# A change to a kernel

A Trainium2 kernel in raw Bass. Each change is traced through the code before it is run; then its result is given, and at the end why.

## The inputs

From the reference program:

~~~python
D_MODEL = 1024
BATCH = 1
SEQ = 1024
DEPTH = 1
CHUNK = 64
HEAD_DIM = 64
A_HEADS = 8
A_KV_HEADS = 2
A_GROUP = A_HEADS // A_KV_HEADS
WINDOW = 128
WINDOW_CHUNKS = WINDOW // CHUNK
BAND = WINDOW_CHUNKS * CHUNK
B_HEADS = 4
B_V_DIM = 2 * HEAD_DIM
Q_BLOCK = 128
A_Q = A_HEADS * HEAD_DIM
A_KV = A_KV_HEADS * HEAD_DIM
B_QK = B_HEADS * 2 * HEAD_DIM
B_V = B_HEADS * B_V_DIM
D_MIX = A_Q + B_V
D_IN = A_Q + 2 * A_KV + 2 * B_QK + B_V
SPLITS = [A_Q, A_Q + A_KV, A_Q + 2 * A_KV, A_Q + 2 * A_KV + B_QK, A_Q + 2 * A_KV + 2 * B_QK]
N_BUCKETS = 32
MAX_DISTANCE = 128
D_FF = 2816
CONV_WIDTH = 3
D_PLE = 256
NEG_INF = -1e30
EPS = 1e-6
kernel_name = 'hybrid_swa_sink_diffattn_convffn_block'
_drawn_inputs = setup_inputs
def setup_inputs(seed: int = 0) -> dict:
    key = jax.random.key(seed)
    ks = jax.random.split(key, 20)
    f32 = jnp.float32
    nrm = lambda k, shp, sc: jax.random.normal(k, shp, f32) * sc
    return {
        'x': nrm(ks[0], (BATCH, SEQ, D_MODEL), 1.0),
        'p': nrm(ks[1], (DEPTH, BATCH, SEQ, D_PLE), 1.0),
        'w_in': nrm(ks[2], (DEPTH, D_MODEL, D_IN), D_MODEL ** -0.5),
        'w_out': nrm(ks[3], (DEPTH, D_MIX, D_MODEL), D_MIX ** -0.5),
        'sinks': nrm(ks[4], (DEPTH, A_HEADS), 0.5),
        'lambda_q': nrm(ks[5], (DEPTH, 2, HEAD_DIM), 0.1),
        'lambda_k': nrm(ks[6], (DEPTH, 2, HEAD_DIM), 0.1),
        'subln_gain': 1.0 + nrm(ks[7], (DEPTH, B_V_DIM), 0.02),
        'rel_bias': nrm(ks[8], (N_BUCKETS, A_HEADS + B_HEADS), 0.5),
        'norm_mix': 1.0 + nrm(ks[9], (DEPTH, D_MODEL), 0.02),
        'norm_ffn': 1.0 + nrm(ks[10], (DEPTH, D_MODEL), 0.02),
        'norm_ple': 1.0 + nrm(ks[11], (DEPTH, D_MODEL), 0.02),
        'w_ffn_in': nrm(ks[12], (DEPTH, D_MODEL, 2 * D_FF), D_MODEL ** -0.5),
        'conv_w': nrm(ks[13], (DEPTH, CONV_WIDTH, D_FF), CONV_WIDTH ** -0.5),
        'conv_b': nrm(ks[14], (DEPTH, D_FF), 0.01),
        'w_ffn_out': nrm(ks[15], (DEPTH, D_FF, D_MODEL), D_FF ** -0.5),
        'w_ple': nrm(ks[16], (DEPTH, D_PLE, D_MODEL), D_PLE ** -0.5),
        'w_ple_gate': nrm(ks[17], (DEPTH, D_MODEL, D_MODEL), D_MODEL ** -0.5),
        'norm_final': 1.0 + nrm(ks[18], (D_MODEL,), 0.02),
    }
def setup_inputs(seed=0):
    import zlib
    import numpy as np
    out = dict(_drawn_inputs(seed))
    spreads = {}
    factors = {'sinks': 64.0,
     'subln_gain': 5.159,
     'norm_mix': 2.819,
     'norm_ffn': 4.352,
     'norm_ple': 64.0,
     'conv_b': 25.338,
     'norm_final': 8.444}
    for name, (base, spread) in spreads.items():
        noise = np.random.default_rng([zlib.crc32(name.encode()), seed]).standard_normal(out[name].shape)
        drawn = base * np.exp(spread * noise) if base else spread * noise
        out[name] = __import__('jax').numpy.asarray(drawn.astype(out[name].dtype))
    for name, factor in factors.items():
        out[name] = (out[name] * factor).astype(out[name].dtype)
    return out
~~~

## The kernel

This version passes the check below. Parts that the changes do not touch are left out, as marked.

~~~python
import math
from contextlib import ExitStack
import numpy as np
import concourse.bass as bass
from concourse import mybir
F32 = mybir.dt.float32
F32R = mybir.dt.float32r
ALU = mybir.AluOpType
ACT = mybir.ActivationFunctionType
AX = mybir.AxisListType
P = 128
D = 1024
SEQ = 1024
KD = D // P
NT = SEQ // P
CHUNK = 64
NCH = SEQ // CHUNK
HD = 64
AH, AKV, BH = 8, 2, 4
# ... lines 20 to 22 left out
DPLE = 256
KP = DPLE // P
# ... lines 25 to 29 left out
HALF = 512
# ... lines 31 to 36 left out
SPLIT3 = ((0, 0), (0, 1), (1, 0))
# ... lines 38 to 48 left out
def build(nc, x, p, w_in, w_out, sinks, lambda_q, lambda_k, subln_gain, rel_bias, norm_mix, norm_ffn,
# ... lines 50 to 61 left out
    first = ExitStack()
    act_t = sb(first, "act_t", [P, 2, KD, SEQ], F32R)
    first.close()
    act_f = sb(ctx, "act_f", [P, 2 * KD * SEQ])
    ident = sb(ctx, "ident", [P, P])
    cols = sb(ctx, "cols", [P, 4 * NF])
    stat = sb(ctx, "stat", [P, 64])
    ps = ctx.enter_context(nc.psum_tensor("ps", [P, 8, HALF], F32))
# ... lines 70 to 95 left out
    e_t = sb(attn, "e_t", [P, 2, 2, SEQ])
    a_t = sb(attn, "a_t", [P, 2, SEQ], F32R)
# ... lines 98 to 114 left out
    wbuf = sb(late, "wbuf", [P, 16 * D], F32R)
    xs = sb(late, "xs", [P, 2, D])
    g_ffn = sb(late, "g_ffn", [P, D])
    a_buf = sb(late, "a_buf", [P, D + 8])
    conv = sb(late, "conv", [P, D])
    gel = sb(late, "gel", [P, D])
# ... lines 121 to 124 left out
    hx = sb(other, "hx", [P, NT, D], F32R)
    wbuf_f = sb(other, "wbuf_f", [P, 16 * D])
# ... lines 127 to 129 left out
    def bits(ap):
        return ap.bitcast(F32)
    def wo(k, part):
        if k < 2:
            return act_t[:, part, 2 + k, :]
        at = {4: (0, 1), 5: (2, 3), 6: (4, 5), 2: (11, 12), 3: (13, 14), 7: (10, 15)}[k][part] * D
        return wbuf[:, at:at + D]
    HALF_X = slice(0, HALF), slice(HALF, SEQ)
# ... lines 138 to 167 left out
    NPROD = len(order)
    nth = {o: i for i, o in enumerate(order)}
    NQ = NF // 2
    NSTEP = 7 * NQ
# ... lines 172 to 188 left out
             ((0, 1), (1, 1)), ((1, 1), (1, 0)), ((1, 0),))
    added = np.cumsum([4 * len(x) for x in QUADS]).tolist()
# ... lines 191 to 198 stand in the diff
        return raw[:, s % 4 // 2, HALF_X[s % 2]]
    O_TILE = (0, 4, 1, 5, 2, 6, 3, 7)
    turn_no = {(1, 0): 1, (2, 0): 2, (3, 0): 3, (1, 1): 4, (4, 0): 5, (2, 1): 6, (3, 1): 7, (1, 2): 8, (4, 1): 9,
               (2, 2): 10, (3, 2): 11, (1, 3): 12, (4, 2): 13, (2, 3): 14, (3, 3): 15, (4, 3): 16}
# ... lines 203 to 214 stand in the diff
    a_scores a_logits a_exp a_probs a_turned a_thi a_tlo a_pv a_ohi a_olo
# ... lines 216 to 222 stand in the diff
    S = type("S", (), sems)
# ... lines 224 to 229 stand in the diff
    tiles = [[(KA0, P)]]
    for s in range(2):
# ... lines 232 to 236 left out
    NTILE = len(tiles)
    NUNIT = 2 * NTILE
    FIRST_UNITS = 7
    w_count = np.cumsum([16 * len(t) for t in tiles]).tolist()
    NA, NBS = 2 * NT, BH * NT
# ... lines 242 to 246 left out
    def turned_with(n):
# ... lines 248 to 250 left out
        return tuple(m for m in ms if 0 <= m < NBS)
    def y_bank(n, m):
# ... lines 253 to 270 stand in the diff
        hh, i = m // NT, m % NT
        if m < VIA_DRAM:
            return mst[:, m % 2, part, 0:P]
        return act_t[:, part, 4 + hh, i * P:(i + 1) * P]
# ... lines 275 to 278 left out
    def tile_dst(j, half, part):
        sl = slice(HALF * half, HALF * (half + 1))
# ... lines 281 to 299 left out
    def row(v, n):
        return bass.AP(v.tensor, v.offset, [[0, P], [1, n]])
    block = ctx.enter_context(nc.Block())
    @block.sync
    def _(sp):
# ... lines 305 to 324 left out
        def load_w(j):
            if j == 0:
                sp.wait_ge(S.wv_lo, 3)
            else:
                sp.wait_ge(S.w_lo, j)
            at = 0
            for c, n in tiles[j]:
                sp.dma_start(w_raw[:, :, at:at + n], w_in_v[:, :, c:c + n]).then_inc(S.w_loaded, 16)
                at += n
# ... lines 334 to 344 left out
        sp.wait_ge(S.tr0, NT)
# ... lines 346 to 353 left out
        for s in range(2):
            for g in range(2):
                for hh in range(2):
                    sp.dma_start(bias_a[HD * hh:HD * hh + HD, s, g, :],
# ... lines 358 to 369 stand in the diff
            if n % 4 == 0:
                load_w(6 + n // 4)
            if n == NA - 1:
                load_w(10)
        def mix_a_back(kt, done):
            g, st = kt // 2, kt % 2
            for l in range(2):
                for e in range(2):
                    at = P * (2 * g + e)
# ... lines 379 to 385 left out
        def residual(t):
            sp.dma_start(h[:, t, :], x[t * P:(t + 1) * P, :]).then_inc(x_again[t], 16)
        def load_wo(j):
            k = WO_ORDER[j]
# ... lines 390 to 395 stand in the diff
            if n in (0, 4):
                load_w(11 + n // 4)
            if n == 10:
                sp.wait_ge(S.a_pv, NA)
# ... lines 400 to 423 stand in the diff
                sp.wait_ge(S.s4, f - 1)
                sp.wait_ge(S.s3, f - 1)
            sp.dma_start(w_tile(f, 0).rearrange("p (k n) -> p k n", k=KD), w_fi[:, :, f * P:(f + 1) * P]
# ... lines 427 to 433 left out
        def store_u(f):
            q = f // 2
            sp.wait_ge(S.u_ready, f + 1)
            if f % 2 == 0:
                if q >= 1:
                    sp.wait_ge(S.u_st, 112 * q)
                sp.dma_start(u_ops[0, q], u_buf(f)[:, 0:HALF]).then_inc(S.u_st, 16)
            else:
                sp.wait_ge(S.u_st, 112 * q + 16)
                sp.dma_start(u_ops[1, q], u_buf(f)[:, 0:HALF]).then_inc(S.u_st, 16)
                sp.dma_start(u_ops[6, q], u_buf(f)[:, HALF:SEQ]).then_inc(S.u_st, 16)
                sp.wait_ge(S.su, 4 * q + 1)
# ... lines 446 to 472 left out
        def load_b(n, q):
# ... lines 474 to 476 left out
            half = n % 2 if n <= 2 else n - 3
# ... lines 478 to 495 left out
        sp.wait_ge(S.prod, nth[5, NF - 1] + 1)
# ... lines 497 to 500 left out
        for s in range(8, NSTEP):
# ... lines 502 to 505 left out
            if s == 9:
                sp.wait_ge(S.prod, nth[3, NF - 1] + 1)
# ... lines 508 to 511 left out
            if 10 <= s <= 13:
# ... lines 513 to 519 stand in the diff
                sp.wait_ge(S.u_st, 112 * NQ)
            for q in range(NQ):
                if s == 16 + 3 * q // 2:
# ... lines 523 to 531 stand in the diff
                    sp.wait_ge(S.op_lo, NPROD + 2 * 5 * NQ)
# ... lines 533 to 547 stand in the diff
        for t in range(NT):
            sp.wait_ge(x_again[t], 48)
        sp.wait_ge(S.u_st, 112 * NQ)
        sp.wait_ge(b_stored[0], 16 * (VIA_DRAM // 2))
        sp.wait_ge(b_stored[1], 16 * (VIA_DRAM // 2))
    @block.gpsimd
    def _(pool):
        nc.gpsimd.memset(ident[:, :], 0.0).then_inc(S.pool_self, 1)
# ... lines 556 to 621 left out
        def su(f):
# ... lines 623 to 668 left out
    def _(act):
        def copy(dst, src, done, scale=1.0):
            nc.scalar.activation(dst, src, ACT.Copy, scale=scale).then_inc(done, 1)
# ... lines 672 to 716 left out
        def unit_hi(u):
            j, half = u // 2, u % 2
            act.wait_ge(S.unit_done, u + 1)
            copy(tile_dst(j, half, 0), unit_src(u), S.unit_hi, unit_scale(j) or 1.0)
# ... lines 721 to 730 stand in the diff
                split_w(next_w[0])
                next_w[0] += 1
        def b_exps(n):
# ... lines 734 to 738 left out
            for m in range(2):
                at = HALF * (1 + 2 * m)
                act.wait_ge(S.b_max, 2 * n + m + 1)
                nc.scalar.activation(e_t[:, pr, m, 0:w], psf[:, at:at + w], ACT.Exp, scale=-1.0,
                                     bias=small[:, o + 2 + m:o + 3 + m],
                                     accum_out=small[:, o + 8 + m:o + 9 + m]).then_inc(S.b_exp, 1)
        def wo_hi(x):
            act.wait_ge(raw_loaded[x % 3], 16 * (x // 3 + 1))
            if x == 0:
                act.wait_ge(S.unit_done, NUNIT)
            if x == 2:
                act.wait_ge(S.b_scores, 2 * (NBS - NT))
            if x == 4:
                act.wait_ge(S.b_scores, 2 * NBS)
            if x == 5:
                act.wait_ge(S.b_pv, NBS)
# ... lines 755 to 759 left out
        for n in range(NA + 3):
            o = 32 * (n % 2)
            if n >= 3:
# ... lines 763 to 766 left out
                copy(mst_a[0:HD, 0, :], ps[0:HD, 6 + m % 2, :], S.a_ohi)
# ... lines 768 to 773 stand in the diff
                for j in range(4):
# ... lines 775 to 782 left out
        def pending_w(n):
            part = b_fill(n - 1) if n >= 1 else None
            if part is not None and part % 2 == 1:
                after_unit(FIRST_UNITS + part // 2)
        for n in range(NBS + 5):
            if 2 <= n <= NBS + 1:
                act.wait_ge(S.b_turned, n - 1)
            for m in turned_with(n - 1):
                act.wait_ge(S.b_yturned, turned_with(n - 1)[-1] + 1)
                if 2 <= m < VIA_DRAM:
                    act.wait_ge(b_stored[m % 2], 16 * (m // 2))
                if m == VIA_DRAM:
                    act.wait_ge(S.unit_done, NUNIT)
# ... lines 796 to 815 left out
            for x in WO_SPLITS.get(n, ()):
                wo_hi(x)
            if 2 <= n < NBS:
                b_exps(n)
# ... lines 820 to 825 stand in the diff
                square(o_t[:, :], sq_out, stat[:, 16 + 3 * (m % 2):17 + 3 * (m % 2)], S.b_sq)
        def op_hi(k):
            if k < 2:
                act.wait_ge(S.oproj, 1)
            elif k < RING:
                act.wait_ge(S.oproj, NT)
            else:
                act.wait_ge(S.prod, user(k - RING) + 1)
# ... lines 834 to 958 left out
        def wg_split(r):
            if r == 0:
# ... lines 961 to 970 stand in the diff
                act.wait_ge(S.tr2, t)
            square(h[:, t, :], xs[:, 0, :], stat[:, 56 + t % 2:57 + t % 2], S.sq2)
# ... lines 973 to 982 stand in the diff
                gelu(NF - 1)
            for k in fills_after(NPROD + s):
                op_hi(k)
            if r == 5 and 1 <= q <= KD:
# ... lines 987 to 991 left out
                ple_norm(1)
# ... lines 993 to 1000 stand in the diff
            if t >= 1 and t + 2 < NT:
                ple_norm(t + 2)
            if t >= 1:
                act.wait_ge(S.h_new, t)
                square(h[:, t - 1, :], conv[:, :], stat[:, 58 + t % 2:59 + t % 2], S.sq3)
            if t < NT:
# ... lines 1007 to 1013 stand in the diff
        self_n = [0]
# ... lines 1015 to 1018 left out
        def low(dst, src, hi, done, scale=None):
            if scale is None:
                ins = nc.vector.tensor_tensor(dst, src, hi.bitcast(F32), ALU.subtract)
            else:
                ins = nc.vector.scalar_tensor_tensor(out=dst, in0=src, scalar=scale, in1=hi.bitcast(F32),
                                                     op0=ALU.mult, op1=ALU.subtract)
            if done is not None:
                ins.then_inc(done, 1)
            return ins
        def mean_eps(src, dst, width, done):
            nc.vector.tensor_scalar(dst, src, 1.0 / width, EPS, ALU.mult, ALU.add).then_inc(done, 1)
# ... lines 1030 to 1036 left out
        def x_lo0(t):
            dve.wait_ge(S.xhi0, t + 1)
            b = 2 * (t % 2)
            sl = slice(t * P, (t + 1) * P)
# ... lines 1041 to 1070 left out
        for j in range(2):
            nc.vector.tensor_tensor(lqk[:, j], lqk[:, j], lqk[:, 2 + j], ALU.mult).then_inc(S.dve_self, 1)
# ... lines 1073 to 1076 left out
        for e in range(2):
            rows = slice(HD * e, HD * e + HD)
# ... lines 1079 to 1081 left out
        nc.vector.tensor_scalar(sinkt[:, 4:8], sinkt[:, 0:4], -1.0, None, ALU.mult).then_inc(S.consts_ready, 1)
        def unit_lo(u):
            j, half = u // 2, u % 2
            dve.wait_ge(S.unit_hi, u + 1)
            low(tile_dst(j, half, 1), unit_src(u), tile_dst(j, half, 0), S.unit_lo,
                unit_scale(j))
        split_w(1)
        for u in range(FIRST_UNITS):
# ... lines 1090 to 1095 stand in the diff
                split_w(next_w[0])
                next_w[0] += 1
# ... lines 1098 to 1108 left out
        def b_diffs(m):
# ... lines 1110 to 1112 left out
            dve.wait_ge(S.b_exp, 2 * m + 2)
# ... lines 1114 to 1120 left out
            nc.vector.scalar_tensor_tensor(out=e_t[:, q, 0, 0:w], in0=e_t[:, q, 1, 0:w],
                                           scalar=small[:, c + 2:c + 3], in1=e_t[:, q, 0, 0:w],
                                           op0=ALU.mult, op1=ALU.add).then_inc(S.b_diff, 1)
        def b_logits(n):
# ... lines 1125 to 1128 left out
            for m in range(2):
                at = HALF * (1 + 2 * m)
# ... lines 1131 to 1134 left out
                nc.vector.tensor_tensor_reduce(
                    out=near, in0=near, in1=bias_b[:, hb, 2 * P - nw:2 * P], scale=1.0,
                    scalar=small[:, o + m:o + m + 1] if w > nw else HIGHEST, op0=ALU.add, op1=ALU.min,
                    accum_out=small[:, o + 2 + m:o + 3 + m]).then_inc(S.b_max, 1)
        def wo_low(x):
# ... lines 1140 to 1149 stand in the diff
                after_unit(FIRST_UNITS + part // 2)
        for n in range(NA + 3):
# ... lines 1152 to 1197 left out
        def pending_w(n):
            part = b_fill(n - 1) if n >= 1 else None
            if part is not None and part % 2 == 1:
                after_unit(FIRST_UNITS + part // 2)
        for n in range(NBS + 5):
# ... lines 1203 to 1215 left out
            part = b_fill(n)
# ... lines 1217 to 1250 left out
        def x_lo(g, j):
# ... lines 1252 to 1254 left out
            if g <= 2:
                sl = slice((j + 4 * (g - 1)) * P, (j + 4 * (g - 1) + 1) * P)
                low(act_t[:, 1, :, sl], src.rearrange("p b (k n) -> p (b k) n", k=4), act_t[:, 0, :, sl], S.xlo1)
            elif g == 3:
                dst = hx[:, :, :].rearrange("p (u j) n -> p u j n", u=2)[:, :, j, :]
                low(dst[:, :, HALF:D], src, dst[:, :, 0:HALF], S.xlo1)
# ... lines 1261 to 1267 stand in the diff
                x_lo(1, 0)
            if i >= 3 and i % 2 == 1:
# ... lines 1270 to 1273 left out
            dve.wait_ge(S.oproj, i + 1)
            nc.vector.tensor_tensor(h[:, t, :], ps[:, b:b + 2, :].rearrange("p b n -> p (b n)"), h[:, t, :],
                                    ALU.add).then_inc(S.h_mid, 1)
# ... lines 1277 to 1279 left out
            nc.vector.scalar_tensor_tensor(out=xs[:, i % 2, :], in0=h[:, t, :], scalar=stat[:, 8 + i:9 + i],
                                           in1=g_ffn[:, :], op0=ALU.mult, op1=ALU.mult).then_inc(S.xs1_ready, 1)
# ... lines 1282 to 1346 left out
        def gated(f):
# ... lines 1348 to 1402 left out
        def h_adds(r, i0, i1):
            for i in range(i0, min(i1, 4 * len(QUADS[r]))):
                m, n = QUADS[r][i // 4]
                t = 4 * m + i % 4
                dve.wait_ge(S.prod, NPROD + NQ * (r + 1))
                if r == 0:
                    dve.wait_ge(x_again[t], 48)
                nc.vector.tensor_tensor(h[:, t, HALF_X[n]], ps[:, banks(r)[i % 4], :], h[:, t, HALF_X[n]], ALU.add
                                        ).then_inc(S.h_fin, 1)
        def ple_norm(t):
            dve.wait_ge(S.sq2, t + 1)
# ... lines 1414 to 1427 stand in the diff
                taps(NF - 1)
            if s == 2:
                gated(NF - 1)
# ... lines 1431 to 1438 left out
            if r == 5 and 1 <= q <= KD:
                dve.wait_ge(S.wg_hi, q)
# ... lines 1441 to 1446 left out
            if (r, q) == (6, 8):
# ... lines 1448 to 1464 stand in the diff
                ple_lo(t + 1)
            if t >= 1 and t + 2 < NT:
                ple_norm(t + 2)
            if t >= 1:
# ... lines 1469 to 1471 left out
                if m >= 1:
                    dve.wait_ge(S.o_stored, 16 * m)
                nc.vector.scalar_tensor_tensor(out=gel[:, :], in0=h[:, m, :], scalar=stat[:, 44 + m:45 + m],
                                               in1=g_fin, op0=ALU.mult, op1=ALU.mult).then_inc(S.o_ready, 1)
    @block.tensor
    def _(pe):
        def mm(dst, lhs, rhs, start, stop):
            return nc.tensor.matmul(dst, lhs, rhs, start=start, stop=stop)
# ... lines 1480 to 1516 left out
        for t in range(2, NT + 1):
# ... lines 1518 to 1524 left out
            if u >= 2:
                pe.wait_ge(S.vlo, u - 1)
            v_proj(u, (0, 1))
        def unit(u, part=None):
            j, half = u // 2, u % 2
            if part != 1:
                pe.wait_ge(S.w_lo, j + 1)
                if u == 0:
                    pe.wait_ge(S.xlo0, NT)
                if u < FIRST_UNITS:
                    if u >= 2:
                        pe.wait_ge(S.unit_lo, u - 1)
                else:
                    pe.wait_ge(S.unit_lo, u)
            for k in range(KD) if part is None else range(KD // 2 * part, KD // 2 * (part + 1)):
                for n, (a, b) in enumerate(SPLIT3):
                    ins = mm(ps[:, unit_bank(u), :], w_sl[:, j % 2, a, k, :],
                             act_t[:, b, k, HALF * half:HALF * (half + 1)],
                             k == 0 and n == 0, k == KD - 1 and n == 2)
# ... lines 1544 to 1568 stand in the diff
            w = P * (i + 1)
            if n == 0:
                pe.wait_ge(S.a_logits, NA)
            if i == 0:
# ... lines 1573 to 1578 stand in the diff
                    for m in range(2):
                        rows = slice(HD * m, HD * m + HD)
                        at = HALF * (1 + 2 * m)
# ... lines 1582 to 1585 left out
        for n in range(NA + 3):
            if n < NA:
# ... lines 1588 to 1590 left out
                if t == 0 and s == 1:
                    pe.wait_ge(S.unit_lo, 10)
                for c in range(2):
                    ch = 2 * t + c
                    k0 = first_key(n, c)
                    for m, (a, b) in enumerate(SPLIT3):
                        for g in range(2):
                            rows = slice(HD * g, HD * g + HD)
# ... lines 1599 to 1602 left out
            if n >= 3:
# ... lines 1604 to 1609 left out
                for g in range(2):
                    for c in range(2):
                        at = P * (2 * g + c)
# ... lines 1613 to 1633 left out
        def y_turn(n):
            for y in turned_with(n - 1):
                pe.wait_ge(S.b_ylo, y + 1)
            for y in turned_with(n):
                pe.wait_ge(S.b_y, y + 1)
                nc.tensor.transpose(y_bank(n, y), y_t[y % 2], ident[:, :]).then_inc(S.b_yturned, 1)
        for n in range(NBS + 2):
            if 2 <= n < NBS:
# ... lines 1642 to 1647 stand in the diff
                pe.wait_ge(S.b_tlo, n - 1)
            y_turn(n)
            if 1 <= n <= NBS:
# ... lines 1651 to 1669 left out
        def oproj(i, rows):
            t = O_TILE[i]
            for k in rows:
                if i <= 1:
# ... lines 1674 to 1679 stand in the diff
                                 wo(k, b)[:, HALF * half:HALF * (half + 1)],
# ... lines 1681 to 1702 stand in the diff
            return ins
        def x_turn(g, j):
# ... lines 1705 to 1710 left out
            elif g == 2:
                pe.wait_ge(S.t_tok, j + 1)
                turn4(t_tmp[1], b)
                turn4(xs[:, 1, HALF:D], b + 1).then_inc(S.tr1, 1)
# ... lines 1715 to 1813 left out
        def step(r, q):
            s = NQ * r + q
            if q == 0:
# ... lines 1817 to 1822 left out
                else:
                    pe.wait_ge(S.h_fin, added[r - 2])
            pe.wait_ge(S.op_lo, NPROD + 2 * s + 2)
            u, w = op(NPROD + 2 * s), op(NPROD + 2 * s + 1)
            for j in range(4):
                for z, (a, b) in enumerate(SPLIT3):
                    ins = mm(ps[:, banks(r)[j], :], u[:, a, j * P:(j + 1) * P], w[:, b, :],
                             q == 0 and z == 0, q == NQ - 1 and z == 2)
# ... lines 1831 to 1842 stand in the diff
                if (r, q) == (6, 4):
                    pe.wait_ge(S.h_fin, added[5])
                    ple_turn(0)
                if (r, q) == (6, 8):
# ... lines 1847 to 1863 stand in the diff
            if t + 2 < NT:
# ... lines 1865 to 1881 stand in the diff
def kernel(**inputs):
# ... lines 1883 to 1890 left out
        elif name not in ('rel_bias', 'norm_final'):
# ... lines 1892 to 1904 left out
~~~

## The check

Each version is built for the chip and then run in the instruction-level simulator with its race detector on. The run must end, and the outputs must be finite and agree with the reference within bounds. A version can fail by a data race, a semaphore race, a deadlock, NaN or inf, wrong values, a read of memory that it has not written, or a refusal by the build. The simulator fills memory that was never written with NaN and refuses most reads of bytes that still belong to an earlier tile. The race detector takes semaphore waits and drains, with what follows from them, as order. Queue order serves between TensorE's matmuls and transposes, except in the row-tile case below; on another engine it does not order a compute instruction's write after an earlier compute instruction's read, whatever the distance. It also counts as data races, when nothing orders them, two engines on one PSUM bank and 32-partition quadrant, reads included; two matmuls from different row tiles of one tiling mode into one bank and quadrant; and two Pool instructions in which different Q7 cores both read or both write the same 16 partitions, the cores being counted from each operand's start partition. A wait on an engine's compute instruction covers its earlier compute instructions. Most reads of SBUF or PSUM bytes last written under another tensor's name are refused, padding included.

## Change 1, to the kernel above

~~~diff
--- before.py
+++ after.py
@@ -191,8 +191,8 @@
     group_bank = ((0, 1, 2, 7), (3, 4, 5, 6))
     def wg_raw(r):
         return act_f[:, (KD + r) * SEQ:(KD + r + 1) * SEQ]
-    def wp_raw(k):
-        return wbuf_f[:, (6 + KP + k) * D:(7 + KP + k) * D]
+    def pw_buf(t):
+        return wbuf_f[:, (8 + t % 2) * D:(9 + t % 2) * D]
     def banks(r):
         return group_bank[r % 2]
     def u_raw(s):
@@ -203,12 +203,37 @@
     def turn_bank(g, j):
         return 4 if turn_no[g, j] % 2 else 6
     ut = wbuf[:, 10 * D:14 * D].rearrange("p (s l n) -> p s l n", s=2, l=2)
-    pt = wbuf[:, 14 * D:15 * D].rearrange("p (s l n) -> p s l n", s=2, l=2)
-    wp = wbuf[:, 6 * D:10 * D].rearrange("p (l k n) -> p l k n", l=2, k=KP)
     g_ple, g_fin = g_ffn, raw[:, 2, :]
-    p_in = xs[:, 1, :].rearrange("p (s n) -> p s n", s=2)
     u_ops = nc.dram_tensor("u_ops", (7, NQ, P, HALF), F32).ap()
     h_mem = nc.dram_tensor("h_mem", (NT, P, D), F32).ap()
+    NITEM = 2 * NT // 2
+    NPU = 2 * NT
+    pw_ops = nc.dram_tensor("pw_ops", (NITEM, P, D), F32).ap()
+    pw_mem = nc.dram_tensor("pw_mem", (NT, P, D), F32).ap()
+    p_all = e_t[:, 0].rearrange("p m (t n) -> p (m t) n", n=DPLE)
+    wp_all = e_t[:, 1]
+    def item_bank(i):
+        return ps[:, 2 + i // 2, :]
+    def item_src(i):
+        return item_bank(i) if i % 2 == 0 else wp_all[:, i // 4, HALF * (i // 2 % 2):HALF * (i // 2 % 2 + 1)]
+    def item_dst(i, part):
+        return a_t[:, i % 2, HALF * part:HALF * (part + 1)]
+    P_AT = {21: 1, 22: 1, 23: 1, 24: 3, 25: 2, 26: 2, 27: 2, 28: 1, 29: 1, 30: 1, 31: 1}
+    def p_units(n):
+        first = sum(c for b, c in P_AT.items() if b < n)
+        return range(first, first + P_AT.get(n, 0))
+    def p_bank(u):
+        at = [p_units(n).index(u) for n in P_AT if u in p_units(n)][0]
+        return 2 * at
+    def pt(t, part, k):
+        at = HALF * part + DPLE * (t % 2) + P * k
+        return act_t[:, t // 2 % 2, 4, at:at + P]
+    def wp(part, k, half):
+        return hx[:, 2 * part + k, HALF * half:HALF * (half + 1)]
+    def gate_bank(t):
+        return ps[:, 3:5, :] if t % 2 else ps[:, 5:7, :]
+    def p_stage(u):
+        return act_f[:, 5 * SEQ + HALF * (u % 2):5 * SEQ + HALF * (u % 2 + 1)]
     names = """a_stored ident_ready cols_in cols_t onehot_in brow_t brow_ready brow_out bias_in consts_in
     consts_ready consts_scaled gain_in sq0 ms0 pow0 xs0_ready tr0 xhi0 xlo0 wv_hi wv_lo vproj vhi vlo vshift
     w_loaded w_hi w_lo unit_done unit_hi unit_lo
@@ -216,7 +241,7 @@
     b_scores b_max b_exp b_diff b_turned b_thi b_tlo b_pv b_part b_sum b_sq b_y b_yturned b_yhi b_ylo
     wo_hi wo_lo mix_c mix_45 mix_23 c_done c_added oproj h_mid sq1 ms1 pow1 xs1_ready tr1 xhi1 xlo1 gffn_in
     t_tok t3_tok op_hi op_lo prod s1 s2 s3 s4 p1_out u2 u4 tap0 c11 c12 c21 c22 conv_done gelu_done
-    u_ready su u_st pad_zero t_low h_fin wp_in wg_hi wg_lo gple_in gfin_in sq2 ms2 pow2 xs2_ready tr2 xhi2 xlo2 gate_done pp_done
+    u_ready su u_st t_low h_fin wg_hi wg_lo pw_st wp_back p_unit p_out sq2 ms2 pow2 xs2_ready tr2 xhi2 xlo2 gate_done
     sig_done gated h_new sq3 ms3 pow3 o_ready o_stored dve_self act_self pool_self""".split()
     for n in names:
         sem(n)
@@ -224,6 +249,7 @@
     def ring(name, n):
         return [ctx.enter_context(nc.semaphore(f"{name}{k}")) for k in range(n)]
     x_loaded, wv_loaded, p_loaded = ring("x_loaded", 4), ring("wv_loaded", NF // 2), ring("p_loaded", 2)
+    p_st = ring("p_st", 2)
     raw_loaded = ring("raw_loaded", 3)
     b_stored = ring("b_stored", 2)
     x_again = ring("x_again", NT)
@@ -253,18 +279,12 @@
         at = 5 * HALF + P * ((n - 1) % NT + 1 if n <= NBS else 0) + P * (m - turned_with(n)[0])
         return psf[:, at:at + P]
     C_ROWS = 2
-    C_FROM = 22
     VIA_DRAM = 2 * NT
+    C_AT = (0, 2, 5, 8, 11, 16)
+    C_TILE = (4, 5, 6, 7, 0, 1, 2, 3)
     def c_units(n):
-        if n < C_FROM:
-            return ()
-        if n < NBS:
-            return (n - C_FROM,)
-        first = NBS - C_FROM + 2 * (n - NBS)
-        return tuple(c for c in (first, first + 1) if c < 2 * NT)
-    def c_bank(c):
-        return c % 2 if c > NBS - C_FROM else 0
-    O_ROWS = (4, 5, 6, 2, 3, 7)
+        return range(C_AT[n - NBS], C_AT[n - NBS + 1]) if n >= NBS else ()
+    O_ROWS = (4, 5, 6, 7, 2, 3)
     WO_ORDER = (0, 1) + O_ROWS
     WO_SPLITS = {20: (0,), 21: (1,), 25: (2,), 26: (3,), NBS + 1: (4,), NBS + 2: (5,), NBS + 3: (6,), NBS + 4: (7,)}
     def mix_dst(m, part):
@@ -358,12 +378,22 @@
                                  bass.AP(bias_rows.tensor, (4 * g + 2 * s + hh) * pitch + REL0 - HD,
                                          [[NREL - 1, HD], [1, P]])).then_inc(S.bias_in, 16)
         sp.dma_start(g_sub[:, :], row(subln_gain, P)).then_inc(S.bias_in, 16)
+        sp.dma_start(p_all, p.rearrange("(t q) n -> q t n", q=P)).then_inc(p_loaded[0], 16)
+        sp.dma_start(wp_all, w_ple.rearrange("(k q) n -> q k n", q=P)).then_inc(p_loaded[1], 16)
         sp.wait_ge(S.vlo, NT)
         sp.wait_ge(S.vhi, NT)
         sp.dma_start(bits(v_a[HD:P, NT:2 * NT]), bits(v_a[0:HD, 0:NT])).then_inc(S.vshift, 16)
         sp.dma_start(bits(v_a[0:HD, NT + 1:2 * NT]), bits(v_a[HD:P, 0:NT - 1])).then_inc(S.vshift, 16)
-        for j in range(3, 6):
-            load_w(j)
+        def item_store(i):
+            sp.wait_ge(S.xlo0, NT + i + 1)
+            sp.dma_start(pw_ops[i], bits(a_t[:, i % 2, :])).then_inc(S.pw_st, 16)
+        load_w(3)
+        for i in range(4):
+            item_store(i)
+        load_w(4)
+        for i in range(4, NITEM):
+            item_store(i)
+        load_w(5)
         for n in range(NA):
             sp.wait_ge(S.a_olo, n + 1)
             sp.dma_start(mix_a[n], bits(mst_a[0:HD])).then_inc(S.a_stored, 16)
@@ -390,6 +420,14 @@
             if j >= 3:
                 sp.wait_ge(S.wo_lo, j - 2)
             sp.dma_start(raw[:, j % 3, :], w_out[k * P:(k + 1) * P, :]).then_inc(raw_loaded[j % 3], 16)
+        def load_pt(pair):
+            sp.wait_ge(S.pw_st, 16 * NITEM)
+            if pair >= 2:
+                sp.wait_ge(S.p_unit, 4 * (pair - 1))
+            sp.dma_start(bits(act_t[:, pair % 2, 4, :]), pw_ops[2 * pair]).then_inc(p_loaded[pair % 2], 16)
+        def p_store(u):
+            sp.wait_ge(S.p_out, u + 1)
+            sp.dma_start(pw_mem[u // 2][:, HALF_X[u % 2]], p_stage(u)).then_inc(p_st[u % 2], 16)
         for n in range(VIA_DRAM):
             sp.wait_ge(S.b_ylo, n + 1)
             sp.dma_start(mix_b[n], bits(mst[:, n % 2])).then_inc(b_stored[n % 2], 16)
@@ -400,24 +438,44 @@
                 sp.wait_ge(S.a_stored, 16 * NA)
                 for j in range(3):
                     load_wo(j)
+            if n == 13:
+                sp.wait_ge(S.w_lo, NTILE)
+                sp.wait_ge(S.pw_st, 16 * NITEM)
+                for i in range(1, NITEM, 2):
+                    k, half = i // 4, i // 2 % 2
+                    for l in range(2):
+                        sp.dma_start(bits(wp(l, k, half)), pw_ops[i][:, HALF_X[l]]).then_inc(S.wp_back, 16)
         sp.wait_ge(S.unit_done, NUNIT)
+        load_pt(0)
+        load_pt(1)
         mix_a_back(0, S.mix_c)
         mix_a_back(1, S.mix_c)
-        sp.wait_ge(S.w_lo, NTILE)
+        for t in range(4, NT):
+            residual(t)
+        load_wo(3)
+        load_wo(4)
+        for u in range(NPU):
+            p_store(u)
+            if u == 3:
+                load_pt(2)
+            if u == 7:
+                load_pt(3)
+                load_wo(5)
+            if u == 9:
+                load_wo(6)
+        sp.wait_ge(S.p_unit, NPU)
         residual(0)
-        residual(1)
-        sp.wait_ge(b_stored[0], 16 * (VIA_DRAM // 2))
-        sp.wait_ge(b_stored[1], 16 * (VIA_DRAM // 2))
+        for e in range(2):
+            sp.wait_ge(b_stored[e], 16 * (VIA_DRAM // 2))
+            sp.wait_ge(p_st[e], 16 * (NPU // 2))
         mix_b_back(0, S.mix_45)
         mix_b_back(1, S.mix_45)
-        for t in range(2, NT):
+        for t in range(1, 4):
             residual(t)
-        for j in range(3, KD - 1):
-            load_wo(j)
+        load_wo(KD - 1)
         sp.wait_ge(S.c_done, 2 * NT)
         mix_a_back(2, S.mix_23)
         mix_a_back(3, S.mix_23)
-        load_wo(KD - 1)
         sp.dma_start(g_ffn[:, :], row(norm_ffn, D)).then_inc(S.gffn_in, 16)
         def load_a(f):
             if f >= 2:
@@ -513,7 +571,7 @@
                 load_b(3, s - 6)
             if s == 13:
                 store_u(NF - 1)
-                sp.dma_start(g_ple[:, :], row(norm_ple, D)).then_inc(S.gple_in, 16)
+                sp.dma_start(g_ple[:, :], row(norm_ple, D)).then_inc(S.gain_in, 16)
             if 14 <= s <= 16:
                 load_b(3, s - 6)
             if s == 16:
@@ -523,9 +581,7 @@
                     load_b(4, q)
                     load_b(2, q)
             if s == 36:
-                for t in range(2):
-                    sp.dma_start(p_in[:, t, 0:DPLE], p[t * P:(t + 1) * P, :]).then_inc(p_loaded[t % 2], 16)
-                sp.dma_start(g_fin, row(norm_final, D)).then_inc(S.gfin_in, 16)
+                sp.dma_start(g_fin, row(norm_final, D)).then_inc(S.gain_in, 16)
             if s >= 5 * NQ + 4 and s < 5 * NQ + 4 + KD:
                 r = s - 5 * NQ - 4
                 if r == 0:
@@ -533,15 +589,14 @@
                     sp.wait_ge(S.t_low, 4 * NQ)
                 sp.dma_start(wg_raw(r), w_ple_gate[r * P:(r + 1) * P, :]).then_inc(wv_loaded[r], 16)
         sp.wait_ge(S.op_lo, NPROD + 2 * (6 * NQ + 8))
-        for k in range(KP):
-            sp.dma_start(wp_raw(k), w_ple[k * P:(k + 1) * P, :]).then_inc(S.wp_in, 16)
-        for t in range(2, NT):
-            sp.wait_ge(S.tr2, t - 1)
-            sp.dma_start(p_in[:, t % 2, 0:DPLE], p[t * P:(t + 1) * P, :]).then_inc(p_loaded[t % 2], 16)
-            if t >= 4:
-                sp.wait_ge(S.o_ready, t - 3)
-                sp.dma_start(out[(t - 4) * P:(t - 3) * P, :], gel[:, :]).then_inc(S.o_stored, 16)
-        for t in range(NT - 4, NT):
+        def load_pw(t):
+            sp.dma_start(pw_buf(t), pw_mem[t]).then_inc(p_loaded[t % 2], 16)
+        load_pw(0)
+        load_pw(1)
+        for t in range(NT):
+            if t + 2 < NT:
+                sp.wait_ge(S.gated, t + 1)
+                load_pw(t + 2)
             sp.wait_ge(S.o_ready, t + 1)
             sp.dma_start(out[t * P:(t + 1) * P, :], gel[:, :]).then_inc(S.o_stored, 16)
         sp.wait_ge(S.o_stored, 16 * NT)
@@ -721,10 +776,21 @@
         split_w(1)
         act.wait_ge(S.consts_ready, 1)
         nc.scalar.activation(lamt[:, 2:4], lamt[:, 0:2], ACT.Exp).then_inc(S.act_self, 1)
+        def item_hi(i):
+            if i % 2 == 0:
+                act.wait_ge(S.tr0, NT + i // 2 + 1)
+            else:
+                act.wait_ge(p_loaded[1], 16)
+            if i >= 2:
+                act.wait_ge(S.pw_st, 16 * (i - 1))
+            copy(item_dst(i, 0), item_src(i), S.xhi0)
         for u in range(FIRST_UNITS):
             unit_hi(u)
             if u % 2 == 1:
                 split_w((u + 3) // 2)
+            if 2 <= u < 6:
+                item_hi(2 * u - 4)
+                item_hi(2 * u - 3)
         next_w = [5]
         def after_unit(u):
             if u % 2 == 1 and next_w[0] < NTILE:
@@ -768,6 +834,8 @@
             if 2 <= n <= NA + 1:
                 m = n - 2
                 act.wait_ge(S.a_turned, m + 1)
+                if m == 0:
+                    act.wait_ge(S.pw_st, 16 * NITEM)
                 copy(a_t[:, 0, 0:HALF], ps[:, 5, :], S.a_thi)
             if n < NA:
                 act.wait_ge(S.a_logits, n + 1)
@@ -820,6 +888,11 @@
             part = b_fill(n)
             if part is not None and part % 2 == 1:
                 unit_hi(FIRST_UNITS + part // 2)
+            for u in p_units(n):
+                act.wait_ge(S.p_unit, u + 1)
+                if u >= 2:
+                    act.wait_ge(p_st[u % 2], 16 * (u // 2))
+                copy(p_stage(u), ps[:, p_bank(u), :], S.p_out)
             if 3 <= n <= NBS + 2:
                 m = n - 3
                 act.wait_ge(S.b_sum, m + 1)
@@ -961,10 +1034,6 @@
                 act.wait_ge(S.t_low, 4 * NQ)
             blk_there(act, r, 5)
             copy(act_t[:, 0, r, :], wg_raw(r), S.wg_hi)
-        def wp_split(k):
-            act.wait_ge(S.wp_in, 16 * KP)
-            act.wait_ge(S.prod, NPROD + NSTEP)
-            copy(wp[:, 0, k, :], wp_raw(k), S.wg_hi)
         def ple_norm(t):
             act.wait_ge(S.h_fin, added[3] + t + 1 if t < 4 else added[5] + t - 3)
             if t >= 1:
@@ -973,10 +1042,9 @@
         def ple_hi(t):
             act.wait_ge(S.tr2, t + 1)
             if t >= 2:
-                act.wait_ge(S.pp_done, t - 1)
+                act.wait_ge(S.gate_done, t - 1)
             b = 3 if t < 2 else 0
-            nc.scalar.activation(ut[:, t % 2, 0, :], ps[:, b:b + 2, :].rearrange("p b n -> p (b n)"), ACT.Copy)
-            copy(pt[:, t % 2, 0, :], ps[:, 5 if t < 2 else 2, 0:DPLE], S.xhi2)
+            copy(ut[:, t % 2, 0, :], ps[:, b:b + 2, :].rearrange("p b n -> p (b n)"), S.xhi2)
         for s in range(NSTEP):
             r, q = s // NQ, s % NQ
             if s == 1:
@@ -993,8 +1061,6 @@
             if (r, q) == (6, 8):
                 ple_hi(1)
                 ple_norm(2)
-        for k in range(KP):
-            wp_split(k)
         for t in range(NT + 1):
             if 2 <= t + 1 < NT:
                 ple_hi(t + 1)
@@ -1007,7 +1073,7 @@
                 act.wait_ge(S.gate_done, t + 1)
                 if t >= 1:
                     act.wait_ge(S.sq3, t)
-                nc.scalar.activation(conv[:, :], ps[:, 3:5, :].rearrange("p b n -> p (b n)"), ACT.Sigmoid
+                nc.scalar.activation(conv[:, :], gate_bank(t).rearrange("p b n -> p (b n)"), ACT.Sigmoid
                                      ).then_inc(S.sig_done, 1)
     @block.vector
     def _(dve):
@@ -1090,6 +1156,10 @@
             unit_lo(u)
             if u % 2 == 1:
                 split_w((u + 3) // 2)
+            if 2 <= u < 6:
+                for i in (2 * u - 4, 2 * u - 3):
+                    dve.wait_ge(S.xhi0, NT + i + 1)
+                    low(item_dst(i, 1), item_src(i), item_dst(i, 0), S.xlo0)
         next_w = [5]
         def after_unit(u):
             if u % 2 == 1 and next_w[0] < NTILE:
@@ -1140,10 +1210,10 @@
             dve.wait_ge(S.wo_hi, x + 1)
             low(wo(WO_ORDER[x], 1), raw[:, x % 3, :], wo(WO_ORDER[x], 0), S.wo_lo)
         def c_add(c):
-            sl = slice(HALF * (c % 2), HALF * (c % 2 + 1))
-            dve.wait_ge(x_again[c // 2], 16)
+            t, sl = C_TILE[c // 2], HALF_X[c % 2]
+            dve.wait_ge(x_again[t], 16)
             dve.wait_ge(S.c_done, c + 1)
-            nc.vector.tensor_tensor(h[:, c // 2, sl], ps[:, c_bank(c), :], h[:, c // 2, sl], ALU.add).then_inc(S.c_added, 1)
+            nc.vector.tensor_tensor(h[:, t, sl], ps[:, c % 2, :], h[:, t, sl], ALU.add).then_inc(S.c_added, 1)
         def fill_lo(part):
             if part is not None and part % 2 == 1:
                 unit_lo(FIRST_UNITS + part // 2)
@@ -1261,7 +1331,7 @@
             else:
                 low(t4x[:, j, HALF:D], ps[:, b, :], t4x[:, j, 0:HALF], S.xlo1)
         dve.wait_ge(S.gffn_in, 16)
-        nc.vector.memset(a_buf[:, 0:2], 0.0).then_inc(S.pad_zero, 1)
+        nc.vector.memset(a_buf[:, 0:2], 0.0)
         for i in range(NT):
             t, j, b = O_TILE[i], i // 2, 2 * (i % 2)
             if i == 2:
@@ -1414,14 +1484,13 @@
             mean_eps(stat[:, 56 + t % 2:57 + t % 2], stat[:, 20 + t:21 + t], D, S.ms2)
             dve.wait_ge(S.pow2, t + 1)
             if t == 0:
-                dve.wait_ge(S.gple_in, 16)
+                dve.wait_ge(S.gain_in, 48)
             nc.vector.scalar_tensor_tensor(out=xs[:, 0, :], in0=h[:, t, :], scalar=stat[:, 28 + t:29 + t],
                                            in1=g_ple[:, :], op0=ALU.mult, op1=ALU.mult).then_inc(S.xs2_ready, 1)
         def ple_lo(t):
             dve.wait_ge(S.xhi2, t + 1)
             b = 3 if t < 2 else 0
-            low(ut[:, t % 2, 1, :], ps[:, b:b + 2, :].rearrange("p b n -> p (b n)"), ut[:, t % 2, 0, :], None)
-            low(pt[:, t % 2, 1, :], ps[:, 5 if t < 2 else 2, 0:DPLE], pt[:, t % 2, 0, :], S.xlo2)
+            low(ut[:, t % 2, 1, :], ps[:, b:b + 2, :].rearrange("p b n -> p (b n)"), ut[:, t % 2, 0, :], S.xlo2)
         for s in range(NSTEP):
             r, q = s // NQ, s % NQ
             if s == 1:
@@ -1448,17 +1517,12 @@
                 ple_lo(1)
                 ple_norm(2)
         h_adds(6, 0, 4)
-        for k in range(KP):
-            dve.wait_ge(S.wg_hi, KD + k + 1)
-            low(wp[:, 1, k, :], wp_raw(k), wp[:, 0, k, :], S.wg_lo)
-        dve.wait_ge(S.gfin_in, 16)
         for t in range(NT + 1):
             if t >= 1:
                 m = t - 1
                 dve.wait_ge(S.sig_done, m + 1)
-                dve.wait_ge(S.pp_done, m + 1)
-                nc.vector.tensor_tensor(conv[:, :], ps[:, 5:7, :].rearrange("p b n -> p (b n)"), conv[:, :],
-                                        ALU.mult).then_inc(S.gated, 1)
+                dve.wait_ge(p_loaded[m % 2], 16 * (4 + m // 2))
+                nc.vector.tensor_tensor(conv[:, :], pw_buf(m), conv[:, :], ALU.mult).then_inc(S.gated, 1)
                 dve.wait_ge(S.gated, m + 1)
                 nc.vector.tensor_tensor(h[:, m, :], conv[:, :], h[:, m, :], ALU.add).then_inc(S.h_new, 1)
             if 2 <= t + 1 < NT:
@@ -1544,25 +1608,47 @@
             if part != 0:
                 ins.then_inc(S.unit_done, 1)
         def c_unit(c):
-            t, half = c // 2, c % 2
+            t, half = C_TILE[c // 2], c % 2
             if c == 0:
                 pe.wait_ge(S.wo_lo, C_ROWS)
                 pe.wait_ge(S.mix_c, 16 * 4 * C_ROWS)
-                pe.wait_ge(S.unit_lo, NUNIT)
-            elif c == NBS - C_FROM + 1:
+                pe.wait_ge(S.p_out, NPU)
+            elif c == 1:
                 pe.wait_ge(S.b_exp, 2 * NBS)
             else:
-                pe.wait_ge(S.c_added, c - 1 if c_bank(c - 1) != c_bank(c) else c)
+                pe.wait_ge(S.c_added, c - 1)
             for k in range(C_ROWS):
                 for n, (a, b) in enumerate(SPLIT3):
-                    ins = mm(ps[:, c_bank(c), :], act_t[:, a, k, t * P:(t + 1) * P],
+                    ins = mm(ps[:, c % 2, :], act_t[:, a, k, t * P:(t + 1) * P],
                              wo(k, b)[:, HALF * half:HALF * (half + 1)], k == 0 and n == 0, k == C_ROWS - 1 and n == 2)
             ins.then_inc(S.c_done, 1)
+        def p_unit(u):
+            t, half = u // 2, u % 2
+            if u == 0:
+                pe.wait_ge(S.wp_back, 16 * NITEM)
+                pe.wait_ge(S.unit_lo, NUNIT)
+            if u % 4 == 0:
+                pe.wait_ge(p_loaded[t // 2 % 2], 16 * (t // 4 + 2))
+            if u >= 1:
+                pe.wait_ge(S.p_out, max(v for v in range(u) if p_bank(v) == p_bank(u) or v == 0) + 1)
+            for k in range(KP):
+                for n, (a, b) in enumerate(SPLIT3):
+                    ins = mm(ps[:, p_bank(u), :], pt(t, a, k), wp(b, k, half), k == 0 and n == 0, k == KP - 1 and n == 2)
+            ins.then_inc(S.p_unit, 1)
         def a_out(m, g, c):
             return ps[0:HD, 6 + m % 2, 2 * P * g:2 * P * (g + 1)].rearrange("d (e c q) -> d e c q", e=2, c=2)[:, :, c, :]
         for u in range(FIRST_UNITS):
             unit(u)
-        pe.wait_ge(S.vlo, NT)
+            if 2 <= u < 6:
+                pe.wait_ge(p_loaded[0], 16)
+                pe.wait_ge(S.vlo, NT)
+                for e in range(2):
+                    for k in range(KP):
+                        at = DPLE * e + P * k
+                        ins = nc.tensor.transpose(item_bank(2 * u - 4)[:, at:at + P],
+                                                  p_all[:, 2 * (u - 2) + e, k * P:(k + 1) * P], ident[:, :])
+                ins.then_inc(S.tr0, 1)
+        pe.wait_ge(S.xlo0, NT + NITEM)
         pe.wait_ge(S.unit_lo, 6)
         def b_score(n):
             hb, i = n // NT, n % NT
@@ -1573,6 +1659,8 @@
                 pe.wait_ge(S.unit_lo, 14 + 4 * hb)
             if n >= 1:
                 pe.wait_ge(S.b_exp, 2 * n)
+            if n == 28:
+                pe.wait_ge(S.p_out, p_units(n)[0])
             for kc in range(0, w, HALF):
                 ke = min(w, kc + HALF)
                 for z, (a, b) in enumerate(SPLIT3):
@@ -1642,6 +1730,8 @@
                 b_score(n)
             if b_fill(n) is not None:
                 unit(FIRST_UNITS + b_fill(n) // 2, b_fill(n) % 2)
+            for u in p_units(n):
+                p_unit(u)
             for c in c_units(n):
                 c_unit(c)
             if 2 <= n <= NBS + 1:
@@ -1674,6 +1764,8 @@
                     pe.wait_ge(S.wo_lo, WO_ORDER.index(k) + 1)
                     if k == 2:
                         pe.wait_ge(S.mix_23, 16 * 8)
+                    if k == 4:
+                        pe.wait_ge(S.mix_45, 16 * 4)
                 for n, (a, b) in enumerate(SPLIT3):
                     for half in range(2):
                         ins = mm(ps[:, 2 * (i % 2) + half, :], act_t[:, a, k, t * P:(t + 1) * P],
@@ -1681,22 +1773,20 @@
                                  k == O_ROWS[0] and n == 0, k == O_ROWS[-1] and n == 2)
             if rows[-1] == O_ROWS[-1]:
                 ins.then_inc(S.oproj, 1)
-        for c in c_units(NBS + 2):
-            c_unit(c)
-        pe.wait_ge(S.mix_45, 16 * 4)
-        pe.wait_ge(S.b_exp, 2 * NBS)
+        for n in (2, 3, 4):
+            for c in c_units(NBS + n):
+                c_unit(c)
+            if n < 4:
+                y_turn(NBS + n)
         oproj(1, O_ROWS[:2])
-        y_turn(NBS + 2)
+        pe.wait_ge(S.b_ylo, 3 * NT)
+        oproj(1, O_ROWS[2:3])
+        pe.wait_ge(S.b_ylo, NBS)
+        oproj(1, O_ROWS[3:4])
         pe.wait_ge(S.c_added, 2 * NT)
-        oproj(0, O_ROWS[:2])
-        y_turn(NBS + 3)
-        pe.wait_ge(S.b_ylo, 3 * NT)
-        for rows in (O_ROWS[2:3], O_ROWS[3:5]):
-            oproj(0, rows)
-            oproj(1, rows)
-        pe.wait_ge(S.b_ylo, NBS)
-        oproj(0, O_ROWS[5:])
-        oproj(1, O_ROWS[5:])
+        oproj(0, O_ROWS[:4])
+        oproj(0, O_ROWS[4:])
+        oproj(1, O_ROWS[4:])
         def turn4(src, bank):
             for k in range(4):
                 ins = nc.tensor.transpose(ps[:, bank, k * P:(k + 1) * P], src[:, k * P:(k + 1) * P], ident[:, :])
@@ -1831,12 +1921,8 @@
             ins.then_inc(S.prod, 1)
         def ple_turn(t):
             pe.wait_ge(S.xs2_ready, t + 1)
-            pe.wait_ge(p_loaded[t % 2], 16 * (t // 2 + 1))
             if t >= 1:
                 pe.wait_ge(S.xlo2, t)
-            for k in range(KP):
-                nc.tensor.transpose(ps[:, 5 if t < 2 else 2, k * P:(k + 1) * P], p_in[:, t % 2, k * P:(k + 1) * P],
-                                    ident[:, :])
             turn8(xs[:, 0, :], 3 if t < 2 else 0, S.tr2)
         for r in range(7):
             for q in range(NQ):
@@ -1847,17 +1933,15 @@
                     ple_turn(1)
                 step(r, q)
         for t in range(NT):
-            pe.wait_ge(S.xlo2, min(t + 1, NT))
-            if t == 0:
-                pe.wait_ge(S.xlo2, 2)
-            if t >= 1:
-                pe.wait_ge(S.sig_done, t)
+            pe.wait_ge(S.xlo2, t + 1)
+            if t >= 2:
+                pe.wait_ge(S.sig_done, t - 1)
             for k in range(KD):
                 if t == 0:
                     pe.wait_ge(S.wg_lo, k + 1)
                 for n, (a, b) in enumerate(SPLIT3):
                     for half in range(2):
-                        ins = mm(ps[:, 3 + half, :], ut[:, t % 2, a, k * P:(k + 1) * P],
+                        ins = mm(gate_bank(t)[:, half, :], ut[:, t % 2, a, k * P:(k + 1) * P],
                                  act_t[:, b, k, HALF * half:HALF * (half + 1)],
                                  k == 0 and n == 0, k == KD - 1 and n == 2)
             ins.then_inc(S.gate_done, 1)
@@ -1865,17 +1949,6 @@
                 if t == 0:
                     pe.wait_ge(S.h_fin, added[6])
                 ple_turn(t + 2)
-            if t == 0:
-                pe.wait_ge(S.wg_lo, KD + KP)
-            if t >= 1:
-                pe.wait_ge(S.gated, t)
-            for k in range(KP):
-                for n, (a, b) in enumerate(SPLIT3):
-                    for half in range(2):
-                        ins = mm(ps[:, 5 + half, :], pt[:, t % 2, a, k * P:(k + 1) * P],
-                                 wp[:, b, k, HALF * half:HALF * (half + 1)],
-                                 k == 0 and n == 0, k == KP - 1 and n == 2)
-            ins.then_inc(S.pp_done, 1)
     ctx.close()
 _INS = ['x', 'p', 'w_in', 'w_out', 'sinks', 'lambda_q', 'lambda_k', 'subln_gain', 'rel_bias', 'norm_mix',
         'norm_ffn', 'norm_ple', 'w_ffn_in', 'conv_w', 'conv_b', 'w_ffn_out', 'w_ple', 'w_ple_gate', 'norm_final']
~~~

### Trace

1. Hunks in order.
- Helpers: `wp_raw`, `pt`, `wp`, `p_in` go; `pw_buf` (wbuf_f 8D..10D), `pw_ops`, `pw_mem`, `p_all`/`wp_all` (e_t), items in a_t, `p_units`, `p_bank`, `p_stage` (act_f row 5), `gate_bank` come.
- Names: `pw_st wp_back p_unit p_out` and ring `p_st` added; `pad_zero wp_in gple_in gfin_in pp_done` removed.
- C units: C_AT, C_TILE and O_ROWS reordered.
- SP: p and w_ple loaded early, eight item stores on `pw_st`, `load_pt`, `p_store`, wp back into hx, residuals reordered, gains on `gain_in`, `load_pw` at the tail.
- ACT/DVE: `item_hi`, item lows, `p_out` copies, smaller `ple_hi`/`ple_lo`, sigmoid bank, product from `pw_buf`.
- PE: p transposes (banks 2..5), `p_unit` (banks 0, 2, 4), new oproj order, gate banks alternating.

2. Item layout. For u=2..5, PE transposes tiles 2(u-2)+e into `item_bank(2u-4)`: banks 2, 3, 4, 5, columns 256e+128k. Items 0, 2, 4, 6 hold tile pairs 0..3, as hi then lo. `load_pt(pair)` reads `pw_ops[2*pair]`, and `pt` uses 512·part+256·(t%2)+128k. They match. Odd items 1, 3, 5, 7 give k=i//4 and half=i//2%2: (0,0), (0,1), (1,0), (1,1). Write-back to `wp(l,k,half)` takes `HALF_X[l]`, so the layout agrees.

3. p_loaded counts. Ring 0: p_all 16, pairs 0 and 2 reach 32 and 48, then `load_pw` from 64. `p_unit` waits `16 * (t // 4 + 2)`: 32, 32, 48, 48 for t=0, 2, 4, 6. The product waits `16 * (4 + m // 2)`: 64 for m=0. `load_pt(2)` needs p_unit 4 and `load_pw(t+2)` needs gated t+1, so one load per ring slot is in flight. These counts hold.

4. The a_t slots. Item i uses `a_t[:, i % 2, ...]`; items 0 and 2 share slot 0. The guard on reuse is
`if i >= 2: act.wait_ge(S.pw_st, 16 * (i - 1))`.
The stores are `sp.wait_ge(S.xlo0, NT + i + 1)` and then `sp.dma_start(pw_ops[i], ...).then_inc(S.pw_st, 16)`, all eight on the one semaphore. Is a store known to have landed before the next is issued?
Trip 0: SP waits xlo0 = NT+1 and issues store 0. Trip 1: SP waits xlo0 = NT+2, the low of item 1. That follows item_hi(1), whose waits are only `p_loaded[1]` at 16 and queue order. Nothing there waits pw_st, so stores 0 and 1 may be in flight together.
item_hi(2) then waits pw_st ≥ 16. The Trainium skill's DMA page says up to 16 engines each post +1, and that two DMAs in flight on one semaphore can fill the count before the earlier one has landed. Eight increments from each would meet 16 while store 0 still reads slot 0.

5. Does another line close it? PE's transposes for items 2 and 3 follow unit 3, but PE waits no pw_st. ACT runs unit_hi(3) before item_hi(2), again with no store wait. SP issues `load_w(3)` before the group and `load_w(4)` after store 3; in trips 0..3 there is only xlo0. Being on the same SP queue does not help: that skill page says completion is not FIFO per issuing engine.
Middle trip: item_hi(3) waits 32, and store 2 can be issued after the low of item 2 with no need for store 1 to have landed, so stores 1 and 2 can mix. The last, item_hi(7), waits 96 while stores 5 and 6 may both be open. The ambiguity repeats.

6. Comparison with the other counted stores. `p_st` is a ring of two: p_out(u) waits `p_st[u%2]` for `16*(u//2)`, and store u needs that copy, so each member has one store open. `b_stored` is the same shape. Waits for the full total (`16 * NITEM` on pw_st, wp_back at 128) cannot be met early. Only the partial pw_st waits are ambiguous.

7. wp write-back at n==13 on SP: waits w_lo NTILE and pw_st 128, then eight DMAs. Could SP block ACT there? ACT's m=15 needs b_stored[1] ≥ 112, and store 13 is issued before this wait. m=16 needs no later store. No cycle is visible. What hx shares addresses with lies in left-out lines, so its overlap cannot be judged.

8. p_unit banks. n=24..27 have w = 128..512, so scores sit in banks 1 and 3 only; `b_score(24)` waits b_exp 48, which frees 2 and 4. Units 3, 4, 5 at n=24 take banks 0, 2, 4. At n=25 u=6 waits p_out 4 and u=7 waits 5. `b_score(28)` waits p_out 12, the sum 1+1+1+3+2+2+2, before w=640 enters bank 2. Units 0..15 fill n=21..31; the total is 16 = NPU. p_stage's act_f row 5 is written only after unit_lo NUNIT, and mix_b_back(1) waits both p_st.

9. c_unit and oproj. c=0 waits p_out NPU for bank 0; c=1 waits b_exp 64 for bank 1; later ones wait c_added c-1, the unit two back in the same bank. C_AT ends at 16. oproj(1) uses banks 2 and 3, after c=1's b_exp wait and p_out NPU; oproj(0) uses 0 and 1 after c_added 16. mix_45 is now waited at k==4, before the first read of row 4.

10. Tail. Gate(0) uses banks 5 and 6, emptied by h_fin added[5] before ple_turn(0). Gate(1) uses 3 and 4 after xlo2 = 2. Gate(t) for t≥2 waits sig_done t-1. ut reuse waits gate_done t-1, the gate of t-2. `gain_in` 48 asks for three loads in all; the first is in left-out lines. A `pad_zero` wait, if there was one, is not shown, and no printed line of the new version uses the name.

11. Early buffers. a_t's A-phase writer waits pw_st 128. e_t is rewritten only after PE's `S.xlo0, NT + NITEM`, which follows all item reads. Both are ordered.

12. Weighing. The fault met first is in the first phase: item_hi(2)'s wait for 16 on pw_st can be met by increments of stores 0 and 1 mixed. It is present in the wait structure whatever the timing. It also leaves the a_t slot reuse unordered against the store's read, so a data-race report is the second possibility. The forecast is a semaphore race on `pw_st`.

Verdict before the run: it fails with a semaphore race (chance of passing: 10 in 100).

### Result

The version failed with a semaphore race.

~~~text
SemaphoreRace: Activation (I-1932) waits for semaphore $200 pw_st >= 16, which can be met by SP (I-120) (incremented it to 16) and also by SP (I-122) (incremented it to 32): on hardware the wait may pass after either.
~~~

## Trying a fix

Steps 4 and 5 found it: Activation's `pw_st >= 16` is item_hi(2)'s wait; SP's two increments, to 16 and to 32, are the stores of items 0 and 1. The repair must order each store's increments after the previous landing, which one SP wait supplies without changing any count.

~~~diff
--- before.py
+++ after.py
@@ -387,4 +387,6 @@
         def item_store(i):
             sp.wait_ge(S.xlo0, NT + i + 1)
+            if i >= 1:
+                sp.wait_ge(S.pw_st, 16 * i)
             sp.dma_start(pw_ops[i], bits(a_t[:, i % 2, :])).then_inc(S.pw_st, 16)
         load_w(3)
~~~

Store i is now issued only after stores 0 to i-1 have landed, so every partial wait of 16·(i-1) names exactly the stores it needs, and the totals of 128 stay. No cycle arises: each SP wait rests on stores already issued. The first fault may have hidden another, mainly in the hx write-back or e_t loads, whose sharing with other buffers rests on left-out lines. Chance of passing: 73 in 100.

The patched version passed the check.

The run confirms that ordering the stores on SP ends the race and exposes no second fault; it was not run on a chip. The patch cures the fault with more order than the slots need: it gives up the overlap of neighbouring stores, which always read different `a_t` slots. The cause's "must order each store's increments after the previous landing" is too strong: one semaphore per slot, with `16 * (i // 2)` in `item_hi`, is another way to mend it; each wait for `16 * NITEM` would then become a wait for 64 on both semaphores.

## Why change 1 failed

The deciding rule, in the Trainium skill's DMA page, is that two DMAs in flight on one semaphore can fill a partial count before the earlier one has landed. On a shared one, an increment that a wait does not count is safe if ordered after the wait or after the increments counted. The new SP wait gives the second order. Before the change no line stored items through `a_t` on such a count.

A chip could be harmed: `item_hi(2)` could overwrite slot 0 while store 0 still reads it, corrupting `pw_ops[0]`, the split of p. Not run on a chip.

The trace in hindsight. Step 4 decided it, with the right wait and the right pair of stores; the 32 and 96 of step 5 recount correctly, as does the ambiguity that it finds at i=3 and i=7.

Step 5 is false in one clause: "PE's transposes for items 2 and 3 follow unit 3". After unit 3 PE transposes only into `item_bank(2)`; item 3 is odd and is read from `wp_all`. The conclusion stands, since PE waits on no store.

The patched version leaves every other line as it was, so its pass settles, for the simulator, the doubts over the hx overlap (step 7), the first `gain_in` load and the dropped `pad_zero` (step 10), which rested on left-out lines. The slot-reuse hazard of step 12 is the same fault.

To carry over. When a change stores a two-slot buffer by DMA with one counting semaphore, check whether store i+1 can be issued both before store i has landed and before the wait that counts store i has passed. If so, the partial count does not prove that store i has landed. A semaphore for each slot, or an order that puts the later store after that wait or after the landing of the stores that it counts, removes the fault.
